# Two modulated transformer layers: differential attention, gated short convolution, gated feed-forward

A Trainium2 kernel in Tile, and a series of changes to it. Each change is traced through the code, then its result is given.

The kernel normalises and modulates 512 latent and 256 context tokens, runs eight heads of differential attention and a gated feed-forward, then a second layer with a gated three-tap convolution and another feed-forward. Most projections split each fp32 operand into an F32R high part and an F32R remainder and add three TensorE products in PSUM. In the head loop an agenda interleaves one head's transposes, scores and value products with the next head's QKV matmuls, or with the output projection during head 7. DMAs on the sync queue bring weights into `raw` tiles, ScalarE copies the high part, and VectorE or GpSimd subtracts to get the low part. Tile pools hold the on-chip data; Tile orders the engines by tile accesses, and `st`, `ap_` and `wk` later reuse the bytes of `aTp` and `aw`.

## The kernel

This version passes the check below.

~~~python
from contextlib import ExitStack
import concourse.bass as bass
import concourse.tile as tile
from concourse import mybir
from concourse._compat import with_exitstack
F32 = mybir.dt.float32
F32R = mybir.dt.float32r
AF = mybir.ActivationFunctionType
ALU = mybir.AluOpType
AX = mybir.AxisListType
PSUM = bass.MemoryType.PSUM
N_WARM = 60
P = 128
SEQ = 512
CTX = 256
TOK = SEQ + CTX
KT = 8
NH = 8
HD = 64
NT = TOK // P
LT = SEQ // P
NJ = 22
NJH = 11
EPS = 1e-6
LAM_INIT = 0.2
BIG = 2.5521177519070385e38
C_C = 0
C_ADAB = 16
C_NORM = C_ADAB + 96
C_CONV = C_NORM + 32
C_GAIN = C_CONV + 24
C_SUBLN = C_GAIN + 256
C_END = C_SUBLN + 1
@with_exitstack
def kernel_body(
    ctx: ExitStack,
    tc: tile.TileContext,
    xT: bass.AP,
    prm: bass.AP,
    crow: bass.AP,
    cst: bass.AP,
    trig: bass.AP,
    ada0: bass.AP,
    adaR: bass.AP,
    wqkv: bass.AP,
    wo: bass.AP,
    wo67: bass.AP,
    wgu: bass.AP,
    wd: bass.AP,
    win: bass.AP,
    wout_a: bass.AP,
    wout_b: bass.AP,
    out: bass.AP,
):
    nc = tc.nc
    def fp(ap):
        return ap.bitcast(F32)
    const = ctx.enter_context(tc.tile_pool(name="const", bufs=1))
    dram = ctx.enter_context(tc.tile_pool(name="dram", bufs=1, space=bass.MemoryType.DRAM))
    prm_sb = const.tile([P, C_END], F32, name="prm_sb")
    nc.sync.dma_start(out=prm_sb, in_=prm)
    cst_sb = const.tile([P, P + 2 + 8 * 32], F32, name="cst_sb")
    ident = cst_sb[:, 0:P]
    sel2 = cst_sb[:, P:P + 2]
    selh = cst_sb[:, P + 2:].rearrange("p (h m) -> p h m", h=NH)
    ones = const.tile([P, P], F32, name="ones")
    nc.vector.memset(ones, 1.0)
    nhalf = const.tile([P, 8], F32, name="nhalf")
    nc.vector.memset(nhalf, -0.5)
    epsc = const.tile([P, 1], F32, name="epsc")
    nc.vector.memset(epsc, EPS)
    mods = const.tile([P, 2, 6, KT], F32, name="mods")
    part = const.tile([P, 2, 2, 6, KT], F32, name="part")
    modc = const.tile([P, 2, KT], F32, name="modc")
    Gc = const.tile([P, 5, KT], F32, name="Gc")
    scrow = const.tile([P, 1024], F32, name="scrow")
    cosg = const.tile([P, LT, 2, HD], F32, name="cosg")
    sing = const.tile([P, LT, 2, HD], F32, name="sing")
    lam = const.tile([P, 4], F32, name="lam")
    subl = const.tile([P, 1], F32, name="subl")
    stat = const.tile([P, P], F32, name="stat")
    nc.vector.memset(stat, 0.0)
    adab = prm_sb[:, C_ADAB:C_ADAB + 96].rearrange("p (l s j) -> p l s j", l=2, s=6)
    normg = prm_sb[:, C_NORM:C_NORM + 32].rearrange("p (l w j) -> p l w j", l=2, w=2)
    convw = prm_sb[:, C_CONV:C_CONV + 24].rearrange("p (j k) -> p j k", k=3)
    gain = prm_sb[:, C_GAIN:C_GAIN + 256].rearrange("p (g d) -> p g d", g=4)
    rstack = ExitStack()
    stA = rstack.enter_context(tc.tile_pool(name="stA", bufs=5, side="right", reuse_waits="tile"))
    oTp = rstack.enter_context(tc.tile_pool(name="oTp", bufs=1, side="right", reuse_waits="tile"))
    oT = [oTp.tile([P, SEQ], F32, name=f"oT{h}", tag=f"oT{h}") for h in range(NH)]
    def stage_attn(src, ncols, tagn, lo_eng):
        raw = stA.tile([P, 768], F32, name=f"raw_{tagn}", tag="raw", bufs=3)
        nc.sync.dma_start(out=raw[:, :ncols], in_=src)
        hi = stA.tile([P, 768], F32R, name=f"hi_{tagn}", tag="hi", bufs=5)
        lo = stA.tile([P, 768], F32R, name=f"lo_{tagn}", tag="lo", bufs=5)
        nc.scalar.copy(out=hi[:, :ncols], in_=raw[:, :ncols])
        lo_eng.tensor_tensor(out=lo[:, :ncols], in0=raw[:, :ncols], in1=fp(hi)[:, :ncols], op=ALU.subtract)
        return hi, lo
    def ada_half(i, half, pool, tag, bufs):
        l, s, j = ada_list[i]
        raw = pool.tile([P, 512], F32, name=f"ada_{i}_{half}", tag=tag, bufs=bufs)
        nc.sync.dma_start(out=raw, in_=adaR[i, :, half * 512:(half + 1) * 512])
        nc.vector.scalar_tensor_tensor(
            out=raw, in0=raw, scalar=1.0, in1=scrow[:, half * 512:(half + 1) * 512],
            op0=ALU.mult, op1=ALU.mult, accum_out=part[:, half, l, s, j:j + 1])
    def ada_done(l, s):
        nc.vector.tensor_tensor(out=mods[:, l, s], in0=part[:, 0, l, s], in1=part[:, 1, l, s], op=ALU.add)
        nc.vector.tensor_tensor(out=mods[:, l, s], in0=mods[:, l, s], in1=adab[:, l, s], op=ALU.add)
    ada_list = [(0, s, j) for s in (2, 3, 4, 5) for j in range(KT)] + [(1, s, j) for s in range(6) for j in range(KT)]
    def gain_cols(dst, sc, l, w):
        nc.vector.scalar_tensor_tensor(out=dst, in0=sc, scalar=1.0, in1=normg[:, l, w], op0=ALU.add, op1=ALU.mult)
    xa = ctx.enter_context(tc.tile_pool(name="xa", bufs=1, reuse_waits="tile"))
    att = ExitStack()
    aTp = att.enter_context(tc.tile_pool(name="aTp", bufs=1, reuse_waits="tile"))
    aTh = [xa.tile([P, SEQ], F32R, name=f"aTh{k}", tag=f"xa{k}") for k in range(KT)]
    aCh = [aTp.tile([P, CTX], F32R, name=f"aCh{k}", tag=f"aCh{k}") for k in range(KT)]
    aTl = [aTp.tile([P, TOK], F32R, name=f"aTl{k}", tag=f"aTl{k}") for k in range(KT)]
    start = ExitStack()
    s0 = start.enter_context(tc.tile_pool(name="s0", bufs=1, reuse_waits="tile"))
    pq0 = start.enter_context(tc.tile_pool(name="pq0", bufs=1, space=PSUM, reuse_waits="tile"))
    xk = []
    for k in range(KT):
        t = s0.tile([P, TOK], F32, name=f"xk{k}", tag=f"xk{k}")
        nc.sync.dma_start(out=t, in_=xT[:, k])
        xk.append(t)
    nc.sync.dma_start(out=cst_sb, in_=cst)
    paux = pq0.tile([P, 512], F32, name="paux", tag="paux")
    pbc = pq0.tile([P, 512], F32, name="pbc", tag="pbc")
    pqkv0 = [pq0.tile([P, 512], F32, name=f"q0_{t}", tag=f"q0_{t}") for t in range(NT)]
    for i in range(N_WARM):
        nc.tensor.matmul(out=pqkv0[0][:, 0:P], lhsT=ones, rhs=ones, start=True, stop=True)
    c32 = s0.tile([P, KT, 32], F32, name="c32")
    nc.vector.memset(c32, 0.0)
    nc.scalar.activation(out=c32[:, :, 0:2], in_=prm_sb[:, C_C:C_C + 16].rearrange("p (k r) -> p k r", r=2), func=AF.Silu)
    ss = s0.tile([P, TOK], F32, name="ss")
    for k in range(KT):
        if k == 0:
            nc.scalar.activation(out=ss, in_=xk[k], func=AF.Square)
        else:
            sq = s0.tile([P, TOK], F32, name=f"sq{k}", tag="sq", bufs=2)
            nc.scalar.activation(out=sq, in_=xk[k], func=AF.Square)
            nc.vector.tensor_tensor(out=ss, in0=ss, in1=sq, op=ALU.add)
    def stats(ssum, ntile, ps_stat, pool, nm):
        for t in range(ntile):
            nc.tensor.matmul(out=ps_stat[:, 2 * t:2 * t + 2], lhsT=ssum[:, t * P:(t + 1) * P], rhs=ones[:, 0:2], start=True, stop=True)
        var = pool.tile([P, 8], F32, name=f"var_{nm}", tag="var")
        nc.vector.tensor_scalar(out=var[:, :ntile], in0=ps_stat[:, 0:2 * ntile].rearrange("p (t r) -> p t r", r=2)[:, :, 0],
                                scalar1=1.0 / 1024.0, scalar2=EPS, op0=ALU.mult, op1=ALU.add)
        rs = pool.tile([P, 8], F32, name=f"rs_{nm}", tag="rs")
        nc.gpsimd.tensor_tensor(out=rs[:, :ntile], in0=var[:, :ntile], in1=nhalf[:, :ntile], op=ALU.pow)
        dgs = []
        for t in range(ntile):
            dg = pool.tile([P, P], F32, name=f"dg_{nm}_{t}", tag="dg", bufs=2)
            nc.vector.tensor_scalar(out=dg, in0=ident, scalar1=rs[:, t:t + 1], scalar2=None, op0=ALU.mult)
            dgs.append(dg)
        return dgs
    def bcast(dgs, bc):
        for dg, o in zip(dgs, bc):
            nc.tensor.matmul(out=o, lhsT=ones, rhs=dg, start=True, stop=True)
    bcs = s0.tile([P, TOK], F32, name="bcs")
    for a, n, pb in ((0, 4, pbc), (4, 2, pqkv0[5])):
        for dg, t in zip(stats(ss[:, a * P:(a + n) * P], n, paux[:, 16 * a:], s0, f"x{a}"), range(n)):
            bcast([dg], [pb[:, t * P:(t + 1) * P]])
        nc.scalar.copy(out=bcs[:, a * P:(a + n) * P], in_=pb[:, 0:n * P])
    for k in range(KT):
        eng = nc.vector if k < 2 else nc.gpsimd
        eng.tensor_tensor(out=xk[k], in0=xk[k], in1=bcs, op=ALU.mult)
    def qkv_unit(h, i, lo_eng):
        return stage_attn(wqkv[h, :, 2 * i:2 * i + 2, :].rearrange("p k n -> p (k n)"), 768, f"w{h}_{i}", lo_eng)
    def qkv_mm(ps, t, kt, W):
        hi, lo = W
        off = (kt % 2) * 384
        n0, n1 = (0, 384) if t < LT else (128, 384)
        ah = aTh[kt][:, t * P:(t + 1) * P] if t < LT else aCh[kt][:, (t - LT) * P:(t - LT + 1) * P]
        al = aTl[kt][:, t * P:(t + 1) * P]
        o = ps[:, n0:n1]
        wh, wl = hi[:, off + n0:off + n1], lo[:, off + n0:off + n1]
        nc.tensor.matmul(out=o, lhsT=ah, rhs=wh, start=(kt == 0), stop=False)
        nc.tensor.matmul(out=o, lhsT=ah, rhs=wl, start=False, stop=False)
        nc.tensor.matmul(out=o, lhsT=al, rhs=wh, start=False, stop=(kt == KT - 1))
    def mod0(k):
        ad = s0.tile([P, KT, 256], F32, name=f"ad{k}", tag="ad", bufs=4)
        nc.sync.dma_start(out=ad, in_=ada0[k])
        pa = pq0.tile([P, 512], F32, name=f"pa{k}", tag="paux")
        for kk in range(KT):
            g = kk % 4
            nc.tensor.matmul(out=pa[32 * g:32 * g + 32, 0:256], lhsT=c32[:, kk, :], rhs=ad[:, kk, :], start=(kk < 4), stop=(kk >= 4))
        ps = s0.tile([P, 256], F32, name=f"pas{k}", tag="pas", bufs=2)
        nc.scalar.copy(out=ps, in_=pa[:, 0:256])
        pm = pq0.tile([P, 512], F32, name=f"pm{k}", tag="pbc")
        nc.tensor.matmul(out=pm[:, 0:2], lhsT=ps[:, 0:P], rhs=sel2, start=True, stop=True)
        nc.tensor.matmul(out=pm[:, 2:4], lhsT=ps[:, P:256], rhs=sel2, start=True, stop=True)
        pmv = pm[:, 0:4].rearrange("p (s r) -> p s r", r=2)
        nc.vector.tensor_tensor(out=mods[:, 0, 0:2, k], in0=pmv[:, :, 0], in1=adab[:, 0, 0:2, k], op=ALU.add)
        nc.vector.tensor_tensor(out=modc[:, :, k], in0=pmv[:, :, 1], in1=adab[:, 0, 0:2, k], op=ALU.add)
        nc.vector.tensor_scalar(out=Gc[:, 0, k:k + 1], in0=mods[:, 0, 1, k:k + 1], scalar1=1.0, scalar2=normg[:, 0, 0, k:k + 1], op0=ALU.add, op1=ALU.mult)
        nc.vector.tensor_scalar(out=Gc[:, 1, k:k + 1], in0=modc[:, 1, k:k + 1], scalar1=1.0, scalar2=normg[:, 0, 0, k:k + 1], op0=ALU.add, op1=ALU.mult)
        for (a, b, G, sh) in ((0, SEQ, Gc[:, 0, k:k + 1], mods[:, 0, 0, k:k + 1]), (SEQ, TOK, Gc[:, 1, k:k + 1], modc[:, 0, k:k + 1])):
            nc.vector.tensor_scalar(out=xk[k][:, a:b], in0=xk[k][:, a:b], scalar1=G, scalar2=sh, op0=ALU.mult, op1=ALU.add)
        for (a, b, hi) in ((0, SEQ, aTh[k]), (SEQ, TOK, aCh[k])):
            nc.scalar.copy(out=hi, in_=xk[k][:, a:b])
            nc.vector.tensor_tensor(out=aTl[k][:, a:b], in0=xk[k][:, a:b], in1=fp(hi), op=ALU.subtract)
    W0 = {}
    for k in range(KT + 1):
        if k < KT:
            mod0(k)
            if k % 2 == 0:
                W0[k // 2] = qkv_unit(0, k // 2, nc.vector)
        if k:
            for t in range(NT):
                qkv_mm(pqkv0[t], t, k - 1, W0[(k - 1) // 2])
    tl_sb = s0.tile([P, 12, HD], F32, name="tl_sb")
    nc.sync.dma_start(out=tl_sb, in_=trig)
    tr_sb = tl_sb[:, 0:8].rearrange("p (s t) d -> p s t d", s=2)
    lamv = tl_sb[:, 8:12]
    nc.sync.dma_start(out=scrow, in_=crow)
    nc.scalar.activation(out=scrow, in_=scrow, func=AF.Silu)
    nc.vector.tensor_scalar(out=gain[:, 0:2], in0=gain[:, 0:2], scalar1=HD ** -0.5, scalar2=None, op0=ALU.mult)
    for qk in range(2):
        nc.vector.tensor_tensor(out=cosg[:, :, qk], in0=tr_sb[:, 0],
                                in1=gain[:, 2 * qk].unsqueeze(1).broadcast_to([P, LT, HD]), op=ALU.mult)
        nc.vector.tensor_tensor(out=sing[:, :, qk], in0=tr_sb[:, 1],
                                in1=gain[:, 2 * qk + 1].unsqueeze(1).broadcast_to([P, LT, HD]), op=ALU.mult)
    nc.vector.tensor_scalar(out=subl, in0=prm_sb[:, C_SUBLN:C_SUBLN + 1], scalar1=1.0 - LAM_INIT, scalar2=None, op0=ALU.mult)
    gk_ctx = gain[:, 2]
    ltmp = s0.tile([P, HD], F32, name="ltmp")
    for i in range(2):
        nc.vector.scalar_tensor_tensor(out=ltmp, in0=lamv[:, 2 * i], scalar=1.0, in1=lamv[:, 2 * i + 1], op0=ALU.mult, op1=ALU.mult, accum_out=lam[:, i:i + 1])
    nc.scalar.activation(out=lam[:, 0:2], in_=lam[:, 0:2], func=AF.Exp)
    nc.vector.tensor_tensor(out=lam[:, 2:3], in0=lam[:, 1:2], in1=lam[:, 0:1], op=ALU.subtract)
    nc.vector.tensor_scalar(out=lam[:, 3:4], in0=lam[:, 2:3], scalar1=-LAM_INIT, scalar2=None, op0=ALU.add)
    neglam = lam[:, 3:4]
    start.close()
    aw = att.enter_context(tc.tile_pool(name="aw", bufs=2, reuse_waits="tile"))
    pp = ExitStack()
    pqk = pp.enter_context(tc.tile_pool(name="pqk", bufs=2, space=PSUM, reuse_waits="tile"))
    psc = pp.enter_context(tc.tile_pool(name="psc", bufs=2, space=PSUM, reuse_waits="tile"))
    ptr = pp.enter_context(tc.tile_pool(name="ptr", bufs=2, space=PSUM, reuse_waits="tile"))
    class Head:
        pass
    def new_head(h):
        o = Head()
        o.h = h
        o.Q = [aw.tile([P, SEQ], F32R, name=f"Q{m}_{h}", tag=f"Q{m}") for m in range(2)]
        o.KH = aw.tile([P, 2, TOK], F32R, name=f"KH_{h}", tag="KH")
        o.KL = aw.tile([P, 2, TOK], F32R, name=f"KL_{h}", tag="KL")
        o.vh = aw.tile([P, NT, P], F32R, name=f"vh_{h}", tag="vh")
        o.vl = aw.tile([P, NT, P], F32R, name=f"vl_{h}", tag="vl")
        o.qrp = None
        o.krp = [None] * 3
        o.AT = {}
        o.a = {}
        return o
    def qkv_post(o, t, ps):
        h = o.h
        lat = t < LT
        n0 = 0 if lat else 128
        ns = 4 if lat else 2
        sq = aw.tile([P, 256], F32, name=f"sq_{h}_{t}", tag="sq", bufs=1)
        nc.scalar.activation(out=sq[:, n0:256], in_=ps[:, n0:256], func=AF.Square)
        st = aw.tile([P, 8], F32, name=f"st_{h}_{t}", tag="st", bufs=2)
        nc.vector.tensor_reduce(out=st[:, 0:ns], in_=sq[:, n0:256].rearrange("p (s d) -> p s d", d=HD), axis=AX.X, op=ALU.add)
        nc.gpsimd.tensor_scalar(out=st[:, 0:ns], in0=st[:, 0:ns], scalar1=1.0 / HD, scalar2=EPS, op0=ALU.mult, op1=ALU.add)
        nc.gpsimd.tensor_tensor(out=st[:, 4:4 + ns], in0=st[:, 0:ns], in1=nhalf[:, 0:ns], op=ALU.pow)
        qn = aw.tile([P, 4, HD], F32, name=f"qn_{h}_{t}", tag="qn", bufs=2)
        nc.vector.tensor_tensor(out=qn[:, 4 - ns:4], in0=ps[:, n0:256].rearrange("p (s d) -> p s d", d=HD),
                                in1=st[:, 4:4 + ns].unsqueeze(2).broadcast_to([P, ns, HD]), op=ALU.mult)
        nc.scalar.copy(out=o.vh[:, t], in_=ps[:, 256:384])
        nc.vector.tensor_tensor(out=o.vl[:, t], in0=ps[:, 256:384], in1=fp(o.vh)[:, t], op=ALU.subtract)
        g = t // 2
        if o.krp[g] is None:
            o.krp[g] = aw.tile([P, 2, 2, 2, HD], F32, name=f"krp_{h}_{g}", tag="krp", bufs=2)
        krp = o.krp[g][:, t % 2]
        if lat:
            if o.qrp is None:
                o.qrp = aw.tile([P, LT, 2, HD], F32, name=f"qrp_{h}", tag="qrp", bufs=1)
            t2 = aw.tile([P, 4, HD], F32, name=f"t2_{h}_{t}", tag="t2", bufs=2)
            q5 = qn.rearrange("p (a m) (u d) -> p a m u d", a=2, u=2)
            t5 = t2.rearrange("p (a m) (u d) -> p a m u d", a=2, u=2)
            s5 = sing[:, t].rearrange("p a (u d) -> p a u d", u=2)
            for u in range(2):
                nc.vector.tensor_tensor(out=t5[:, :, :, u], in0=q5[:, :, :, 1 - u],
                                        in1=s5[:, :, u].unsqueeze(2).broadcast_to([P, 2, 2, 32]), op=ALU.mult)
            q4 = qn.rearrange("p (a m) d -> p a m d", a=2)
            nc.vector.tensor_tensor(out=q4, in0=q4, in1=cosg[:, t].unsqueeze(2).broadcast_to([P, 2, 2, HD]), op=ALU.mult)
            nc.gpsimd.tensor_tensor(out=o.qrp[:, t], in0=qn[:, 0:2], in1=t2[:, 0:2], op=ALU.add)
            nc.gpsimd.tensor_tensor(out=krp, in0=qn[:, 2:4].unsqueeze(2).broadcast_to([P, 2, 2, HD]),
                                    in1=t2[:, 2:4].unsqueeze(2).broadcast_to([P, 2, 2, HD]), op=ALU.add)
        else:
            for u in range(2):
                nc.vector.tensor_tensor(out=krp[:, :, u], in0=qn[:, 2:4], in1=gk_ctx.unsqueeze(1).broadcast_to([P, 2, HD]), op=ALU.mult)
    def trans_q(o):
        h = o.h
        p = ptr.tile([P, 512], F32, name=f"tq_{h}", tag="tr")
        for t in range(LT):
            nc.tensor.transpose(out=p[:, t * P:(t + 1) * P], in_=o.qrp[:, t].rearrange("p m d -> p (m d)"), identity=ident)
        for m in range(2):
            a, b = m * 64, 64 - m * 64
            nc.scalar.copy(out=o.Q[m][a:a + 64], in_=p[a:a + 64])
            nc.vector.tensor_tensor(out=o.Q[m][b:b + 64], in0=p[a:a + 64], in1=fp(o.Q[m])[a:a + 64], op=ALU.subtract)
    def trans_k(o, g):
        h = o.h
        p = ptr.tile([P, 2, 2, P], F32, name=f"tk_{h}_{g}", tag="tr")
        for m in range(2):
            for tt in range(2):
                nc.tensor.transpose(out=p[:, m, tt], in_=o.krp[g][:, tt, m].rearrange("p u d -> p (u d)"), identity=ident)
        pv = p.rearrange("p m t c -> p m (t c)")
        sl = slice(g * 256, (g + 1) * 256)
        nc.scalar.copy(out=o.KH[:, :, sl], in_=pv)
        nc.vector.tensor_tensor(out=o.KL[:, :, sl], in0=pv, in1=fp(o.KH)[:, :, sl], op=ALU.subtract)
    def scores(o, t):
        h = o.h
        e = []
        l = aw.tile([P, 8], F32, name=f"l_{h}_{t}", tag="l", bufs=2)
        for m in range(2):
            s = psc.tile([P, 2, 512], F32, name=f"s_{h}_{t}_{m}", tag="s")
            qs = o.Q[m][:, t * P:(t + 1) * P]
            for half in range(2):
                ks = slice(half * 384, (half + 1) * 384)
                nc.tensor.matmul(out=s[:, half, 0:384], lhsT=qs, rhs=o.KH[:, m, ks], start=True, stop=False)
                nc.tensor.matmul(out=s[:, half, 0:384], lhsT=qs, rhs=o.KL[:, m, ks], start=False, stop=True)
            nc.vector.tensor_reduce(out=l[:, m:m + 1], in_=s[:, :, 0:384], axis=AX.XY, op=ALU.max, negate=True)
            em = aw.tile([P, TOK], F32, name=f"e{m}_{h}_{t}", tag=f"e{m}", bufs=2 - m)
            nc.scalar.activation(out=em.rearrange("p (a b) -> p a b", a=2), in_=s[:, :, 0:384], func=AF.Exp,
                                 bias=l[:, m:m + 1], scale=1.0, accum_out=l[:, 2 + m:3 + m])
            e.append(em)
        nc.vector.reciprocal(out=l[:, 4:6], in_=l[:, 2:4])
        nc.vector.tensor_tensor(out=l[:, 6:7], in0=l[:, 5:6], in1=neglam, op=ALU.mult)
        nc.scalar.activation(out=e[1], in_=e[1], func=AF.Copy, scale=l[:, 6:7])
        nc.vector.scalar_tensor_tensor(out=e[0], in0=e[0], scalar=l[:, 4:5], in1=e[1], op0=ALU.mult, op1=ALU.add)
        return e[0]
    def trans_a(o, t, a):
        h = o.h
        half = t // 2
        if t % 2 == 0:
            o.ATh = aw.tile([P, NT, 256], F32R, name=f"ATh_{h}_{half}", tag="ATh")
            o.ATl = aw.tile([P, NT, 256], F32R, name=f"ATl_{h}_{half}", tag="ATl")
            o.AT[half] = (o.ATh, o.ATl)
        c0 = (t % 2) * P
        for g in range(2):
            p = ptr.tile([P, 3, P], F32, name=f"ta_{h}_{t}_{g}", tag="tr")
            for i in range(3):
                nc.tensor.transpose(out=p[:, i], in_=a[:, (3 * g + i) * P:(3 * g + i + 1) * P], identity=ident)
            hi = o.ATh[:, 3 * g:3 * g + 3, c0:c0 + P]
            nc.scalar.copy(out=hi, in_=p)
            nc.vector.tensor_tensor(out=o.ATl[:, 3 * g:3 * g + 3, c0:c0 + P], in0=p, in1=fp(o.ATh)[:, 3 * g:3 * g + 3, c0:c0 + P], op=ALU.subtract)
    def pv(o, half):
        h = o.h
        ATh, ATl = o.AT[half]
        p = ptr.tile([P, 256], F32, name=f"pv_{h}_{half}", tag="tr")
        for k in range(NT):
            nc.tensor.matmul(out=p, lhsT=o.vh[:, k], rhs=ATh[:, k], start=(k == 0), stop=False)
            nc.tensor.matmul(out=p, lhsT=o.vh[:, k], rhs=ATl[:, k], start=False, stop=False)
            nc.tensor.matmul(out=p, lhsT=o.vl[:, k], rhs=ATh[:, k], start=False, stop=(k == NT - 1))
        if half == 0:
            o.osq = aw.tile([P, SEQ], F32, name=f"osq_{h}", tag="osq", bufs=1)
        sl = slice(half * 256, half * 256 + 256)
        nc.scalar.activation(out=o.osq[:, sl], in_=p, func=AF.Square)
        nc.scalar.copy(out=oT[h][:, sl], in_=p)
        nc.vector.tensor_scalar(out=o.osq[:, sl], in0=o.osq[:, sl], scalar1=BIG, scalar2=None, op0=ALU.min)
        if half == 1:
            p2 = ptr.tile([P, P], F32, name=f"po_{h}", tag="tr")
            for g in range(4):
                nc.tensor.matmul(out=p2[32 * g:32 * g + 32, :], lhsT=selh[:, h], rhs=o.osq[:, g * P:(g + 1) * P], start=True, stop=True)
            nc.vector.tensor_tensor(out=stat, in0=p2, in1=stat, op=ALU.add)
    rst_dram = dram.tile([4, NH, P], F32, name="rst_dram")
    def o_rstd(b):
        t = stA.tile([P, 768], F32, name=f"or_{b}", tag="raw", bufs=3)
        r, m = t[:, 0:P], t[:, P:2 * P]
        nc.vector.tensor_scalar(out=r, in0=stat, scalar1=BIG, scalar2=None, op0=ALU.min)
        nc.scalar.activation(out=r, in_=r, func=AF.Sqrt, bias=epsc, scale=1.0 / P)
        nc.vector.reciprocal(out=m, in_=r)
        nc.vector.scalar_tensor_tensor(out=m, in0=stat, scalar=BIG, in1=m, op0=ALU.is_lt, op1=ALU.mult)
        return m
    def o_scale_dma(m, h0, h1):
        for g in range(4):
            nc.sync.dma_start(out=rst_dram[g, h0:h1], in_=m[32 * g + h0:32 * g + h1, :])
    def o_apply(k):
        bc = stA.tile([P, 768], F32, name=f"obc{k}", tag="raw", bufs=3)
        nc.sync.dma_start(out=bc[:, :SEQ].rearrange("p (g q) -> p g q", g=4), in_=rst_dram[:, k, :].partition_broadcast(P))
        nc.vector.scalar_tensor_tensor(out=oT[k], in0=oT[k], scalar=subl, in1=bc[:, :SEQ], op0=ALU.mult, op1=ALU.mult)
    def o_split(k, hi):
        pool, tag = (aw, f"Q{k}") if k < 2 else (oTp, f"oT{k - 2}")
        lo = pool.tile([P, SEQ], F32R, name=f"ol{k}", tag=tag)
        nc.scalar.copy(out=hi, in_=oT[k])
        nc.vector.tensor_tensor(out=lo, in0=oT[k], in1=fp(hi), op=ALU.subtract)
        oparts[k] = (hi, lo)
    oparts = {}
    n_ada = [0]
    def ada_some(n, pool, tag, bufs):
        for _ in range(n):
            if n_ada[0] < 2 * len(ada_list):
                i, half = divmod(n_ada[0], 2)
                ada_half(i, half, pool, tag, bufs)
                n_ada[0] += 1
                if half == 1 and ada_list[i][2] == KT - 1:
                    ada_done(ada_list[i][0], ada_list[i][1])
    ht = []
    def mm3(ps, W, c0, xh, xl, first, last):
        wh, wl = W[0][:, c0:c0 + P], W[1][:, c0:c0 + P]
        nc.tensor.matmul(out=ps, lhsT=wh, rhs=xh, start=first, stop=False)
        nc.tensor.matmul(out=ps, lhsT=wh, rhs=xl, start=False, stop=False)
        nc.tensor.matmul(out=ps, lhsT=wl, rhs=xh, start=False, stop=last)
    def fill_qkv(nxt, W, t):
        ps = pqk.tile([P, 512], F32, name=f"pq_{nxt.h}_{t}", tag="pq")
        for kt in range(KT):
            qkv_mm(ps, t, kt, W[kt // 2])
            if kt == 3:
                yield
        qkv_post(nxt, t, ps)
        yield
    def fill_wo(n):
        W = stage_attn(wo[n, :, 0:6].rearrange("p k m -> p (k m)"), 768, f"wo{n}", nc.vector)
        ps = pqk.tile([P, 512], F32, name=f"pw_{n}", tag="pq")
        for k in range(6):
            mm3(ps, W, k * P, *oparts[k], k == 0, k == 5)
            if k == 2:
                yield
        t = xa.tile([P, SEQ], F32, name=f"h{n}", tag=f"xa{n}")
        nc.sync.dma_start(out=t, in_=xT[:, n, 0:SEQ])
        nc.vector.scalar_tensor_tensor(out=t, in0=ps, scalar=mods[:, 0, 2, n:n + 1], in1=t, op0=ALU.mult, op1=ALU.add)
        ht.append(t)
        yield
    def sc(o, t):
        return lambda: o.a.__setitem__(t, scores(o, t))
    def ta(o, t):
        return lambda: trans_a(o, t, o.a[t])
    def events(o, base):
        h = o.h
        e = []
        if h == 0:
            e += [(4, lambda: trans_k(o, 0)), (4, lambda: trans_k(o, 1)), (5, lambda: trans_q(o)), (5, lambda: trans_k(o, 2))]
            off = 3
        else:
            e += [(0, lambda: trans_k(o, 1)), (0, lambda: trans_q(o)), (2, lambda: trans_k(o, 2))]
            off = 0
        if h < NH - 1:
            at = (3, 4, 6, 6, 8, 8, 10, 10, 11, 13)
        else:
            at = (3, 4, 5, 5, 6, 7, 8, 8, 9, 10)
        todo = (sc(o, 0), sc(o, 1), ta(o, 0), sc(o, 2), ta(o, 1), sc(o, 3), ta(o, 2), lambda: pv(o, 0), ta(o, 3), lambda: pv(o, 1))
        e += [(p + off, f) for p, f in zip(at, todo)]
        return [(base + p, f) for p, f in e]
    heads = [new_head(0)]
    for t in range(NT):
        qkv_post(heads[0], t, pqkv0[t])
    agenda = []
    for h in range(NH):
        o = heads[h]
        agenda += events(o, 12 * h)
        nxt = None
        if h + 1 < NH:
            nxt = new_head(h + 1)
            heads.append(nxt)
            W = [qkv_unit(h + 1, i, nc.vector if i == 2 else nc.gpsimd) for i in range(4)]
            agenda.append((12 * h + 7, lambda nxt=nxt: trans_k(nxt, 0)))
        if h == 6:
            def first_six(o=o):
                o_scale_dma(o_rstd(0), 0, 6)
            agenda.append((12 * h + 4, first_six))
            for k in range(6):
                agenda.append((12 * h + 6 + k // 2, lambda k=k: o_apply(k)))
            def hi3(k0, tag):
                t = aw.tile([P, 3, SEQ], F32R, name=f"oh{k0}", tag=tag)
                for i in range(3):
                    o_split(k0 + i, t[:, i])
            agenda.append((12 * h + 9, lambda: hi3(0, "KH")))
            agenda.append((12 * h + 10, lambda: hi3(3, "KL")))
        agenda.sort(key=lambda e: e[0])
        for slot in range(6 if h < NH - 1 else KT):
            g = fill_qkv(nxt, W, slot) if nxt is not None else fill_wo(slot)
            for half in range(2):
                while agenda and agenda[0][0] <= 12 * h + 2 * slot + half:
                    agenda.pop(0)[1]()
                next(g)
            if h < NH - 1:
                ada_some(1, stA, "raw", 3)
            else:
                ada_some(1 if slot < 6 else 0, stA, "raw", 3)
    assert not agenda
    m = o_rstd(1)
    oh67 = [stA.tile([P, 768], F32R, name=f"oh{k}", tag="raw", bufs=3)[:, 0:SEQ] for k in (6, 7)]
    for k in (6, 7):
        pb = ptr.tile([P, 512], F32, name=f"pob{k}", tag="tr")
        for g in range(4):
            r = 32 * g + k
            nc.tensor.matmul(out=pb[:, g * P:(g + 1) * P], lhsT=ident[:, r:r + 1].broadcast_to([P, P]), rhs=m, start=True, stop=True)
        nc.vector.scalar_tensor_tensor(out=oT[k], in0=oT[k], scalar=subl, in1=pb, op0=ALU.mult, op1=ALU.mult)
        o_split(k, oh67[k - 6])
    w67 = [stage_attn(wo67[:, 3 * i:min(3 * i + 3, KT)].rearrange("p n k m -> p (n k m)"), 768 if i < 2 else 512, f"w67_{i}", nc.vector) for i in range(3)]
    pp.close()
    att.close()
    HALVES = (slice(0, 256), slice(256, 512))
    FULL = slice(0, 512)
    ps8 = ctx.enter_context(tc.tile_pool(name="ps8", bufs=8, space=PSUM, reuse_waits="tile"))
    st = ctx.enter_context(tc.tile_pool(name="st", bufs=7, reuse_waits="tile"))
    ap_ = ctx.enter_context(tc.tile_pool(name="ap_", bufs=1, reuse_waits="tile"))
    wk = ctx.enter_context(tc.tile_pool(name="wk", bufs=2, reuse_waits="tile"))
    def stage(src, ncols, tagn):
        raw = st.tile([P, 1024], F32, name=f"sr_{tagn}", tag="raw", bufs=3)
        nc.sync.dma_start(out=raw[:, :ncols], in_=src)
        hi = st.tile([P, 1024], F32R, name=f"sh_{tagn}", tag="hi")
        lo = st.tile([P, 1024], F32R, name=f"sl_{tagn}", tag="lo")
        nc.scalar.copy(out=hi[:, :ncols], in_=raw[:, :ncols])
        nc.vector.tensor_tensor(out=lo[:, :ncols], in0=raw[:, :ncols], in1=fp(hi)[:, :ncols], op=ALU.subtract)
        return hi, lo
    def bank(nm):
        return ps8.tile([P, 512], F32, name=nm, tag="ps")
    ssum = {}
    def residual(n, ps, gcol, nm, s=FULL):
        h = ht[n][:, s]
        nc.vector.scalar_tensor_tensor(out=h, in0=ps, scalar=gcol[:, n:n + 1], in1=h, op0=ALU.mult, op1=ALU.add)
        if nm is None:
            return
        if nm not in ssum:
            ssum[nm] = wk.tile([P, SEQ], F32, name=f"ss_{nm}", tag="ss", bufs=1)
        if n == 0:
            nc.scalar.activation(out=ssum[nm][:, s], in_=h, func=AF.Square)
        else:
            sq = wk.tile([P, SEQ], F32, name=f"sq_{nm}_{n}_{s.start}", tag="sqn", bufs=2)
            nc.scalar.activation(out=sq[:, s], in_=h, func=AF.Square)
            nc.vector.tensor_tensor(out=ssum[nm][:, s], in0=ssum[nm][:, s], in1=sq[:, s], op=ALU.add)
    class Norm:
        def __init__(self, nm, G, sh):
            self.nm, self.G, self.sh = nm, G, sh
            self.xh = [ap_.tile([P, SEQ], F32R, name=f"xh_{nm}_{k}", tag=f"xh{k}") for k in range(KT)]
            self.xl = [ap_.tile([P, SEQ], F32R, name=f"xl_{nm}_{k}", tag=f"xl{k}") for k in range(KT)]
        def stats(self, i):
            self.dg = stats(ssum[self.nm][:, HALVES[i]], 2, bank(f"pst_{self.nm}{i}"), wk, f"{self.nm}{i}")
        def apply(self, i):
            s = HALVES[i]
            pb = bank(f"pb_{self.nm}{i}")
            bcast(self.dg, [pb[:, t * P:(t + 1) * P] for t in range(2)])
            for k in range(KT):
                u = wk.tile([P, 256], F32, name=f"u_{self.nm}_{i}_{k}", tag="u", bufs=3)
                sh = self.sh[:, k:k + 1]
                nc.vector.scalar_tensor_tensor(out=u, in0=ht[k][:, s], scalar=self.G[:, k:k + 1], in1=pb[:, 0:256], op0=ALU.mult, op1=ALU.mult)
                nc.scalar.activation(out=self.xh[k][:, s], in_=u, func=AF.Identity, bias=sh, scale=1.0)
                nc.vector.scalar_tensor_tensor(out=self.xl[k][:, s], in0=u, scalar=sh, in1=fp(self.xh[k])[:, s], op0=ALU.add, op1=ALU.subtract)
    def turn(last, norm):
        for f in last:
            f(0)
        mid = len(last) // 2
        for f in last[:mid]:
            f(1)
        norm.stats(0)
        for f in last[mid:]:
            f(1)
        norm.apply(0)
    def group(U, norm, nm):
        res = []
        for i, s in enumerate(HALVES):
            pss = [bank(f"pf_{nm}_{i}_{j}") for j in range(4)]
            for k in range(KT):
                for j in range(4):
                    mm3(pss[j][:, 0:256], U[j], k * P, norm.xh[k][:, s], norm.xl[k][:, s], k == 0, k == KT - 1)
                if i == 0 and k == 1:
                    norm.stats(1)
                if i == 0 and k == 3:
                    norm.apply(1)
            res.append(pss)
        return res
    gcol = mods[:, 0, 2]
    def wo_last(n):
        def f(i):
            W = w67[n // 3]
            ps = bank(f"pw67_{n}_{i}")
            for j in range(2):
                xh, xl = oparts[6 + j]
                mm3(ps[:, 0:256], W, ((n % 3) * 2 + j) * P, xh[:, HALVES[i]], xl[:, HALVES[i]], j == 0, j == 1)
            residual(n, ps[:, 0:256], gcol, "n0b", HALVES[i])
        return f
    gain_cols(Gc[:, 2], mods[:, 0, 4], 0, 1)
    norm = Norm("n0b", Gc[:, 2], mods[:, 0, 3])
    turn([wo_last(n) for n in range(KT)], norm)
    rstack.close()
    gp = ctx.enter_context(tc.tile_pool(name="gp", bufs=12, side="right", reuse_waits="tile"))
    def gate_tiles(nm):
        return gp.tile([P, SEQ], F32R, name=f"gh_{nm}", tag="gh"), gp.tile([P, SEQ], F32R, name=f"gl_{nm}", tag="gl")
    def gate(ps_g, ps_u, ab, nm, s=FULL):
        a, b = ab
        t = wk.tile([P, SEQ], F32, name=f"sl_{nm}_{s.start}", tag="silu", bufs=2)
        nc.scalar.activation(out=t[:, s], in_=ps_g, func=AF.Silu)
        nc.vector.tensor_tensor(out=t[:, s], in0=t[:, s], in1=ps_u, op=ALU.mult)
        nc.vector.tensor_copy(out=a[:, s], in_=t[:, s])
        nc.vector.tensor_tensor(out=b[:, s], in0=t[:, s], in1=fp(a)[:, s], op=ALU.subtract)
    def ffn(l, norm, gcol, ada_per, nxt):
        def unit(j, w):
            return stage(wgu[l, j, :, w].rearrange("p k m -> p (k m)"), 1024, f"gu{l}_{j}_{w}")
        for half in range(2):
            gs = []
            jj = 0
            if half == 0:
                U = [unit(i // 2, i % 2) for i in range(4)]
                res = group(U, norm, f"gu{l}")
                gs = [gate_tiles(f"{l}_{j}") for j in range(2)]
                for i, s in enumerate(HALVES):
                    for j in range(2):
                        gate(res[i][2 * j][:, 0:256], res[i][2 * j + 1][:, 0:256], gs[j], f"{l}_{j}", s)
                jj = 2
            while jj < NJH:
                j = half * NJH + jj
                pgu = []
                for w in range(2):
                    U = unit(j, w)
                    ps = bank(f"pg{l}_{j}_{w}")
                    for k in range(KT):
                        mm3(ps, U, k * P, norm.xh[k], norm.xl[k], k == 0, k == KT - 1)
                    pgu.append(ps)
                gs.append(gate_tiles(f"{l}_{j}"))
                gate(pgu[0], pgu[1], gs[-1], f"{l}_{j}")
                ada_some(ada_per, st, "raw", 3)
                jj += 1
            def down(n, s, W, nm):
                ps = bank(f"pd{l}_{half}_{n}_{s.start}")
                o = ps[:, 0:s.stop - s.start]
                for k in range(NJH):
                    w, kk = (W[0], k) if k < 6 else (W[1], k - 6)
                    mm3(o, w, kk * P, gs[k][0][:, s], gs[k][1][:, s], k == 0, k == NJH - 1)
                residual(n, o, gcol, nm, s)
            last = []
            for n in range(KT):
                W = (stage(wd[l, half, n, :, 0:6].rearrange("p k m -> p (k m)"), 768, f"d{l}_{half}_{n}a"),
                     stage(wd[l, half, n, :, 6:11].rearrange("p k m -> p (k m)"), 640, f"d{l}_{half}_{n}b"))
                if half and nxt is not None and n >= 6:
                    last.append(lambda i, n=n, W=W: down(n, HALVES[i], W, nxt.nm))
                else:
                    down(n, FULL, W, nxt.nm if half and nxt is not None else None)
                if half and nxt is None:
                    nc.sync.dma_start(out=out[n], in_=ht[n])
            if last:
                while n_ada[0] < 2 * len(ada_list):
                    ada_some(1, st, "raw", 3)
                gain_cols(Gc[:, 3], mods[:, 1, 1], 1, 0)
                gain_cols(Gc[:, 4], mods[:, 1, 4], 1, 1)
                turn(last, nxt)
    nxt = Norm("n1a", Gc[:, 3], mods[:, 1, 0])
    ffn(0, norm, mods[:, 0, 5], 5, nxt)
    norm = nxt
    zp = [ap_.tile([P, SEQ + 2], F32, name=f"z{i}", tag=f"z{i}") for i in range(2)]
    for z in zp:
        nc.vector.memset(z, 0.0)
    ys = []
    def conv_post(f, pr):
        z = zp[f % 2]
        parts = HALVES if any(isinstance(p, list) for p in pr.values()) else (FULL,)
        def view(s, w):
            p = pr[w]
            if isinstance(p, list):
                return p[s.start // 256][:, 0:256]
            return p[:, s]
        for s in parts:
            cs = wk.tile([P, SEQ], F32, name=f"cs_{f}_{s.start}", tag="silu", bufs=2)
            nc.scalar.copy(out=cs[:, s], in_=view(s, 1))
            nc.vector.tensor_tensor(out=z[:, s.start + 1:s.stop + 1], in0=cs[:, s], in1=view(s, 2), op=ALU.mult)
        y = wk.tile([P, SEQ], F32, name=f"y_{f}", tag="y", bufs=2)
        nc.vector.tensor_scalar(out=y, in0=z[:, 0:SEQ], scalar1=convw[:, f, 0:1], scalar2=None, op0=ALU.mult)
        for i in (1, 2):
            nc.vector.scalar_tensor_tensor(out=y, in0=z[:, i:i + SEQ], scalar=convw[:, f, i:i + 1], in1=y, op0=ALU.mult, op1=ALU.add)
        for s in parts:
            nc.vector.tensor_tensor(out=y[:, s], in0=y[:, s], in1=view(s, 0), op=ALU.mult)
        a = gp.tile([P, SEQ], F32R, name=f"yh_{f}", tag="gh")
        b = gp.tile([P, SEQ], F32R, name=f"yl_{f}", tag="gl")
        nc.scalar.copy(out=a, in_=y)
        nc.vector.tensor_tensor(out=b, in0=y, in1=fp(a), op=ALU.subtract)
        ys.append((a, b))
    def win_unit(f, w):
        return stage(win[f, :, w].rearrange("p k m -> p (k m)"), 1024, f"in{f}_{w}")
    first = [(0, 1), (0, 2), (0, 0), (1, 1)]
    res = group([win_unit(f, w) for f, w in first], norm, "in")
    pre = {fw: [res[0][j], res[1][j]] for j, fw in enumerate(first)}
    for f in range(KT):
        pr = {}
        for w in (1, 2, 0):
            if (f, w) in pre:
                pr[w] = pre[(f, w)]
                continue
            W = win_unit(f, w)
            pr[w] = bank(f"pi_{f}_{w}")
            for k in range(KT):
                mm3(pr[w], W, k * P, norm.xh[k], norm.xl[k], k == 0, k == KT - 1)
        conv_post(f, pr)
    gcol = mods[:, 1, 2]
    norm = Norm("n1b", Gc[:, 4], mods[:, 1, 3])
    pss = [bank(f"py_{n}") for n in range(4)]
    for k in range(KT):
        W = stage(wout_a[k], 512, f"ya{k}")
        for n in range(4):
            mm3(pss[n], W, n * P, ys[k][0], ys[k][1], k == 0, k == KT - 1)
    for n in range(4):
        residual(n, pss[n], gcol, norm.nm)
    def wout_n(n, W, s):
        ps = bank(f"py_{n}_{s.start}")
        o = ps[:, 0:s.stop - s.start]
        for k in range(KT):
            mm3(o, W, k * P, ys[k][0][:, s], ys[k][1][:, s], k == 0, k == KT - 1)
        residual(n, o, gcol, norm.nm, s)
    last = []
    for n in range(4, KT):
        W = stage(wout_b[n - 4].rearrange("p k m -> p (k m)"), 1024, f"yb{n}")
        if n < 6:
            wout_n(n, W, FULL)
        else:
            last.append(lambda i, n=n, W=W: wout_n(n, W, HALVES[i]))
    turn(last, norm)
    ffn(1, norm, mods[:, 1, 5], 0, None)
_INS = ["xT", "prm", "crow", "cst", "trig", "ada0", "adaR", "wqkv", "wo", "wo67", "wgu", "wd", "win", "wout_a", "wout_b"]
_OUTS = [((8, 128, 512), "float32")]
def _layout(i):
    import numpy as np
    perm = np.concatenate([np.arange(0, 16), np.arange(32, 48), np.arange(16, 32), np.arange(48, 64)])
    swap = np.concatenate([perm[32:], perm[:32]])
    def cols(v):
        return v.reshape(-1, P).T
    d = {}
    x, ctx = np.asarray(i["x"])[0], np.asarray(i["ctx"])[0]
    d["xT"] = np.concatenate([x, ctx], 0).T.reshape(KT, P, TOK).transpose(1, 0, 2)
    c, cc = np.asarray(i["c"])[0], np.asarray(i["c_ctx"])
    rep = lambda v: np.broadcast_to(v, (P, v.shape[-1]))
    ada_b = np.asarray(i["ada_b"])
    qg, kg = np.asarray(i["diff_q_norm"])[0], np.asarray(i["diff_k_norm"])[0]
    d["prm"] = np.concatenate(
        [np.stack([cols(c), cols(cc)], 2).reshape(P, 16), cols(ada_b.reshape(-1)),
         cols(np.stack([np.asarray(i["norm1"]), np.asarray(i["norm2"])], 1).reshape(-1)),
         np.asarray(i["sc_conv_w"])[0].T.reshape(KT, P, 3).transpose(1, 0, 2).reshape(P, 24),
         rep(qg[perm]), rep(qg[swap]), rep(kg[perm]), rep(kg[swap]),
         np.asarray(i["diff_subln"])[0].reshape(P, 1)], 1)
    d["crow"] = rep(c)
    sel2 = np.zeros((P, 2), np.float32)
    for g in range(4):
        for r in range(2):
            sel2[32 * g + r, r] = 1.0
    selh = np.zeros((P, NH, 32), np.float32)
    for h in range(NH):
        selh[:, h, h] = 1.0
    d["cst"] = np.concatenate([np.eye(P, dtype=np.float32), sel2, selh.reshape(P, -1)], 1)
    inv = np.float32(10000.0) ** (-np.arange(16, dtype=np.float32) / np.float32(16))
    tok = np.arange(SEQ)
    ar = (tok // 64).astype(np.float32)[:, None] * inv[None]
    ac = (tok % 64).astype(np.float32)[:, None] * inv[None]
    ang = np.concatenate([ar, ac, ar, ac], 1).astype(np.float32)
    sgn = np.concatenate([-np.ones(32), np.ones(32)]).astype(np.float32)
    tab = np.stack([np.cos(ang), np.sin(ang) * sgn], 0).astype(np.float32)
    lams = np.stack([rep(np.asarray(i["diff_lam_" + n])[0]) for n in ("q1", "k1", "q2", "k2")], 1)
    d["trig"] = np.concatenate([tab.reshape(8, P, HD).transpose(1, 0, 2), lams], 1)
    ada = np.asarray(i["ada_w"])
    a6 = ada.reshape(2, KT, P, 6, KT, P)
    d["ada0"] = a6[0][:, :, 0:2].transpose(3, 1, 0, 2, 4).reshape(KT, P, KT, 256)
    rows = ada.transpose(0, 2, 1).reshape(2, 6, KT, P, 1024)
    d["adaR"] = np.concatenate([rows[0, 2:].reshape(-1, P, 1024), rows[1].reshape(-1, P, 1024)], 0)
    w = np.asarray(i["diff_w_qkv"])[0]
    wq = w[:, 0:1024].reshape(1024, 2, NH, HD)[..., perm]
    wk = w[:, 1024:2048].reshape(1024, 2, NH, HD)[..., perm]
    wv = w[:, 2048:].reshape(1024, NH, P)
    pk = np.concatenate([wq[:, 0], wq[:, 1], wk[:, 0], wk[:, 1], wv], 2)
    d["wqkv"] = pk.reshape(KT, P, NH, 384).transpose(2, 1, 0, 3)
    def out_proj(m):
        m = m.reshape(KT, P, 1024)
        return m[:, :, 0:512], m[:, :, 512:].reshape(KT, P, 4, P).transpose(2, 1, 0, 3)
    d["wo"] = np.asarray(i["diff_w_o"])[0].reshape(KT, P, KT, P).transpose(2, 1, 0, 3)
    d["wo67"] = d["wo"][:, :, 6:8].transpose(1, 0, 2, 3)
    d["wout_a"], d["wout_b"] = out_proj(np.asarray(i["sc_w_out"])[0])
    d["wgu"] = np.asarray(i["ffn_w_gate_up"]).reshape(2, KT, P, 2, NJ, P).transpose(0, 4, 2, 3, 1, 5)
    d["wd"] = np.asarray(i["ffn_w_down"]).reshape(2, 2, NJH, P, KT, P).transpose(0, 1, 4, 3, 2, 5)
    d["win"] = np.asarray(i["sc_w_in"])[0].reshape(KT, P, 3, KT, P).transpose(3, 1, 2, 0, 4)
    return d
def kernel(**inputs):
    import numpy as _np
    import concourse.bacc as _bacc
    import concourse.tile as _tile
    from concourse import mybir as _mybir
    from concourse.bass_utils import run_bass_kernel_spmd as _run
    nc = _bacc.Bacc("TRN2", target_bir_lowering=False, num_devices=1)
    d = _layout(inputs)
    arrays, args = {}, []
    for name in _INS:
        a = _np.ascontiguousarray(d[name])
        arrays[f"in_{name}_dram"] = a
        args.append(nc.dram_tensor(f"in_{name}_dram", a.shape, _mybir.dt.from_np(a.dtype), kind="ExternalInput").ap())
    for i, (shape, dtype) in enumerate(_OUTS):
        dt = _mybir.dt.from_np(_np.dtype(dtype))
        args.append(nc.dram_tensor(f"out_{i}_dram", shape, dt, kind="ExternalOutput").ap())
    with _tile.TileContext(nc) as tc:
        kernel_body(tc, *args)
    r = _run(nc, [arrays], core_ids=[0])
    o = r.results[0]["out_0_dram"]
    return _np.ascontiguousarray(o.reshape(1024, 512).T).reshape(1, 512, 1024)
~~~

## The check

Each version is built for the chip and then run in the instruction-level simulator with its race detector on. The run must end, and the outputs must be finite and agree with the reference within bounds. A version can fail by a data race (a PSUM bank conflict among them), a semaphore race, a deadlock, NaN or inf, wrong values, a read of memory that it has not written, or a refusal by the build. The simulator fills memory that was never written with NaN and refuses most reads of bytes that still belong to an earlier tile. Tile gives a tile its slot at its first write; tiles of one tag take their slots in the order in which the code first writes them, while other ready work may be reordered; a deadlock over slots is found when the kernel is built.

## Change 1, to the kernel above

~~~diff
--- before.py
+++ after.py
@@ -87,7 +87,7 @@
     rstack = ExitStack()
     stA = rstack.enter_context(tc.tile_pool(name="stA", bufs=5, side="right", reuse_waits="tile"))
     oTp = rstack.enter_context(tc.tile_pool(name="oTp", bufs=1, side="right", reuse_waits="tile"))
-    oT = [oTp.tile([P, SEQ], F32, name=f"oT{h}", tag=f"oT{h}") for h in range(NH)]
+    oT = [oTp.tile([P, SEQ], F32R, name=f"oT{h}", tag=f"oT{h}") for h in range(NH)]
     def stage_attn(src, ncols, tagn, lo_eng):
         raw = stA.tile([P, 768], F32, name=f"raw_{tagn}", tag="raw", bufs=3)
         nc.sync.dma_start(out=raw[:, :ncols], in_=src)
@@ -112,8 +112,7 @@
     xa = ctx.enter_context(tc.tile_pool(name="xa", bufs=1, reuse_waits="tile"))
     att = ExitStack()
     aTp = att.enter_context(tc.tile_pool(name="aTp", bufs=1, reuse_waits="tile"))
-    aTh = [xa.tile([P, SEQ], F32R, name=f"aTh{k}", tag=f"xa{k}") for k in range(KT)]
-    aCh = [aTp.tile([P, CTX], F32R, name=f"aCh{k}", tag=f"aCh{k}") for k in range(KT)]
+    aTh = [xa.tile([P, TOK], F32R, name=f"aTh{k}", tag=f"xa{k}") for k in range(KT)]
     aTl = [aTp.tile([P, TOK], F32R, name=f"aTl{k}", tag=f"aTl{k}") for k in range(KT)]
     start = ExitStack()
     s0 = start.enter_context(tc.tile_pool(name="s0", bufs=1, reuse_waits="tile"))
@@ -171,13 +170,12 @@
         hi, lo = W
         off = (kt % 2) * 384
         n0, n1 = (0, 384) if t < LT else (128, 384)
-        ah = aTh[kt][:, t * P:(t + 1) * P] if t < LT else aCh[kt][:, (t - LT) * P:(t - LT + 1) * P]
-        al = aTl[kt][:, t * P:(t + 1) * P]
+        tok = slice(t * P, (t + 1) * P)
         o = ps[:, n0:n1]
         wh, wl = hi[:, off + n0:off + n1], lo[:, off + n0:off + n1]
-        nc.tensor.matmul(out=o, lhsT=ah, rhs=wh, start=(kt == 0), stop=False)
-        nc.tensor.matmul(out=o, lhsT=ah, rhs=wl, start=False, stop=False)
-        nc.tensor.matmul(out=o, lhsT=al, rhs=wh, start=False, stop=(kt == KT - 1))
+        nc.tensor.matmul(out=o, lhsT=aTh[kt][:, tok], rhs=wh, start=(kt == 0), stop=False)
+        nc.tensor.matmul(out=o, lhsT=aTh[kt][:, tok], rhs=wl, start=False, stop=False)
+        nc.tensor.matmul(out=o, lhsT=aTl[kt][:, tok], rhs=wh, start=False, stop=(kt == KT - 1))
     def mod0(k):
         ad = s0.tile([P, KT, 256], F32, name=f"ad{k}", tag="ad", bufs=4)
         nc.sync.dma_start(out=ad, in_=ada0[k])
@@ -197,9 +195,8 @@
         nc.vector.tensor_scalar(out=Gc[:, 1, k:k + 1], in0=modc[:, 1, k:k + 1], scalar1=1.0, scalar2=normg[:, 0, 0, k:k + 1], op0=ALU.add, op1=ALU.mult)
         for (a, b, G, sh) in ((0, SEQ, Gc[:, 0, k:k + 1], mods[:, 0, 0, k:k + 1]), (SEQ, TOK, Gc[:, 1, k:k + 1], modc[:, 0, k:k + 1])):
             nc.vector.tensor_scalar(out=xk[k][:, a:b], in0=xk[k][:, a:b], scalar1=G, scalar2=sh, op0=ALU.mult, op1=ALU.add)
-        for (a, b, hi) in ((0, SEQ, aTh[k]), (SEQ, TOK, aCh[k])):
-            nc.scalar.copy(out=hi, in_=xk[k][:, a:b])
-            nc.vector.tensor_tensor(out=aTl[k][:, a:b], in0=xk[k][:, a:b], in1=fp(hi), op=ALU.subtract)
+        nc.scalar.copy(out=aTh[k], in_=xk[k])
+        nc.vector.tensor_tensor(out=aTl[k], in0=xk[k], in1=fp(aTh[k]), op=ALU.subtract)
     W0 = {}
     for k in range(KT + 1):
         if k < KT:
@@ -356,7 +353,7 @@
             o.osq = aw.tile([P, SEQ], F32, name=f"osq_{h}", tag="osq", bufs=1)
         sl = slice(half * 256, half * 256 + 256)
         nc.scalar.activation(out=o.osq[:, sl], in_=p, func=AF.Square)
-        nc.scalar.copy(out=oT[h][:, sl], in_=p)
+        nc.scalar.copy(out=fp(oT[h])[:, sl], in_=p)
         nc.vector.tensor_scalar(out=o.osq[:, sl], in0=o.osq[:, sl], scalar1=BIG, scalar2=None, op0=ALU.min)
         if half == 1:
             p2 = ptr.tile([P, P], F32, name=f"po_{h}", tag="tr")
@@ -365,8 +362,8 @@
             nc.vector.tensor_tensor(out=stat, in0=p2, in1=stat, op=ALU.add)
     rst_dram = dram.tile([4, NH, P], F32, name="rst_dram")
     def o_rstd(b):
-        t = stA.tile([P, 768], F32, name=f"or_{b}", tag="raw", bufs=3)
-        r, m = t[:, 0:P], t[:, P:2 * P]
+        r = aw.tile([P, P], F32, name=f"or_{b}", tag="orr", bufs=1)
+        m = aw.tile([P, P], F32, name=f"om_{b}", tag="orm", bufs=1)
         nc.vector.tensor_scalar(out=r, in0=stat, scalar1=BIG, scalar2=None, op0=ALU.min)
         nc.scalar.activation(out=r, in_=r, func=AF.Sqrt, bias=epsc, scale=1.0 / P)
         nc.vector.reciprocal(out=m, in_=r)
@@ -378,13 +375,11 @@
     def o_apply(k):
         bc = stA.tile([P, 768], F32, name=f"obc{k}", tag="raw", bufs=3)
         nc.sync.dma_start(out=bc[:, :SEQ].rearrange("p (g q) -> p g q", g=4), in_=rst_dram[:, k, :].partition_broadcast(P))
-        nc.vector.scalar_tensor_tensor(out=oT[k], in0=oT[k], scalar=subl, in1=bc[:, :SEQ], op0=ALU.mult, op1=ALU.mult)
+        nc.vector.scalar_tensor_tensor(out=fp(oT[k]), in0=fp(oT[k]), scalar=subl, in1=bc[:, :SEQ], op0=ALU.mult, op1=ALU.mult)
     def o_split(k, hi):
-        pool, tag = (aw, f"Q{k}") if k < 2 else (oTp, f"oT{k - 2}")
-        lo = pool.tile([P, SEQ], F32R, name=f"ol{k}", tag=tag)
-        nc.scalar.copy(out=hi, in_=oT[k])
-        nc.vector.tensor_tensor(out=lo, in0=oT[k], in1=fp(hi), op=ALU.subtract)
-        oparts[k] = (hi, lo)
+        nc.scalar.copy(out=hi, in_=fp(oT[k]))
+        nc.vector.tensor_tensor(out=oT[k], in0=fp(oT[k]), in1=fp(hi), op=ALU.subtract)
+        oparts[k] = (hi, oT[k])
     oparts = {}
     n_ada = [0]
     def ada_some(n, pool, tag, bufs):
@@ -479,13 +474,13 @@
                 ada_some(1 if slot < 6 else 0, stA, "raw", 3)
     assert not agenda
     m = o_rstd(1)
-    oh67 = [stA.tile([P, 768], F32R, name=f"oh{k}", tag="raw", bufs=3)[:, 0:SEQ] for k in (6, 7)]
+    oh67 = [aw.tile([P, SEQ], F32R, name=f"oh{k}", tag=f"Q{k - 6}") for k in (6, 7)]
     for k in (6, 7):
         pb = ptr.tile([P, 512], F32, name=f"pob{k}", tag="tr")
         for g in range(4):
             r = 32 * g + k
             nc.tensor.matmul(out=pb[:, g * P:(g + 1) * P], lhsT=ident[:, r:r + 1].broadcast_to([P, P]), rhs=m, start=True, stop=True)
-        nc.vector.scalar_tensor_tensor(out=oT[k], in0=oT[k], scalar=subl, in1=pb, op0=ALU.mult, op1=ALU.mult)
+        nc.vector.scalar_tensor_tensor(out=fp(oT[k]), in0=fp(oT[k]), scalar=subl, in1=pb, op0=ALU.mult, op1=ALU.mult)
         o_split(k, oh67[k - 6])
     w67 = [stage_attn(wo67[:, 3 * i:min(3 * i + 3, KT)].rearrange("p n k m -> p (n k m)"), 768 if i < 2 else 512, f"w67_{i}", nc.vector) for i in range(3)]
     pp.close()
~~~

The change declares oT as F32R with fp views, merges aCh into a TOK-wide aTh, splits oT in place, and moves o_rstd's tiles and oh67 into aw. Two things are to be checked: whether the wider xa slots fit in SBUF beside stA, oTp, st, ap_ and wk, and whether the oh67 tiles keep their bytes until wo_last reads them after att.close().

`aTh` is now `[P, TOK]`, 768 × 4 bytes = 3 KB, so the eight `xa` slots take 24 KB, while `aTp` without `aCh` falls from 32 to 24 KB. In attention const 13.6875, xa 24, aTp 24, aw 91.125, stA 39 and oTp 16 make 207.8125 KB. The Trainium skill's SBUF page leaves about 208 KB of 224, so that phase fits.

`xa` is opened on `ctx` and survives `att.close()`; its slots stay 3 KB although `h{n}` needs 2. `rstack.close()` comes only after `turn`, so stA and oTp still hold 55 KB. With const 13.6875, xa 24, st 12 + 28 + 28 and ap_ 32 + 4.0625 the sum is 196.75 KB, leaving about 11.25. `wk` needs ss 2, sqn 4, var and rs 0.125, dg 1, u 3, silu 4 and y 4: 18.125 KB. It has no room.

The `oh67` tiles lie in `aw`, and `wo_last` reads them after `att.close()`. Their slots are a matter for the scheduler on leaving `TileContext`; pool space runs out earlier, while `kernel_body` is traced.

Verdict: the build refuses it.

Result: the version was refused by the build.

~~~text
ValueError: Not enough space for pool "wk" with 18.125 kb per partition, max_allocated=0 in MemoryType.SB. There was 11.09375 kb per partition left
  Pool allocated at kernel.py:493
  line 779, in kernel: kernel_body(tc, *args)
~~~

## Change 2, to the kernel above

~~~diff
--- before.py
+++ after.py
@@ -356,7 +356,7 @@
             o.osq = aw.tile([P, SEQ], F32, name=f"osq_{h}", tag="osq", bufs=1)
         sl = slice(half * 256, half * 256 + 256)
         nc.scalar.activation(out=o.osq[:, sl], in_=p, func=AF.Square)
-        nc.scalar.copy(out=oT[h][:, sl], in_=p)
+        nc.scalar.copy(out=fp(oT[h])[:, sl], in_=p)
         nc.vector.tensor_scalar(out=o.osq[:, sl], in0=o.osq[:, sl], scalar1=BIG, scalar2=None, op0=ALU.min)
         if half == 1:
             p2 = ptr.tile([P, P], F32, name=f"po_{h}", tag="tr")
@@ -365,8 +365,8 @@
             nc.vector.tensor_tensor(out=stat, in0=p2, in1=stat, op=ALU.add)
     rst_dram = dram.tile([4, NH, P], F32, name="rst_dram")
     def o_rstd(b):
-        t = stA.tile([P, 768], F32, name=f"or_{b}", tag="raw", bufs=3)
-        r, m = t[:, 0:P], t[:, P:2 * P]
+        r = aw.tile([P, P], F32, name=f"or_{b}", tag="orr", bufs=1)
+        m = aw.tile([P, P], F32, name=f"om_{b}", tag="orm", bufs=1)
         nc.vector.tensor_scalar(out=r, in0=stat, scalar1=BIG, scalar2=None, op0=ALU.min)
         nc.scalar.activation(out=r, in_=r, func=AF.Sqrt, bias=epsc, scale=1.0 / P)
         nc.vector.reciprocal(out=m, in_=r)
~~~

The change gives o_rstd two single-buffered aw tiles, orr and orm, in place of one raw tile from stA, and writes oT through fp in pv. Two things are to be checked: whether aw with the two added tags fits in SBUF beside const, xa, aTp, stA and oTp, and whether om_0 is fully read by o_scale_dma before om_1 takes the orm slot.

`orr` and `orm` are `[P, P]` F32 tiles of 512 bytes with one buffer each, 1 KB together. The other tags of `aw` are Q0 and Q1 8 KB, KH and KL 24, vh and vl 12, ATh and ATl 24, e0 and e1 9, sq, qn, t2, qrp, krp and osq 13, st and l 0.125. That makes 91.125. With const 13.6875, xa 16, aTp 32, stA 39 and oTp 16 the sum is 207.8125 KB. The Trainium skill's SBUF page gives 224 less 16 of descriptor scratch, about 208, so the pools fit.

`om_0` is read by the four DMAs of `o_scale_dma(o_rstd(0), 0, 6)`. `om_1` is first written by `nc.vector.reciprocal(out=m, in_=r)` after the head loop. Its tag has one slot, released when every access of `om_0` is done, those four reads last. They stand earlier in the code and need nothing that waits for `om_1`, so no circle forms. Eight matmuls into `pob6` and `pob7` read `om_1` before `att.close()`. In `pv`, `fp` of an F32 tile stays F32.

Verdict: it passes the check.

Result: the version passed the check.

## Change 3, on top of change 2

~~~diff
--- before.py
+++ after.py
@@ -112,8 +112,7 @@
     xa = ctx.enter_context(tc.tile_pool(name="xa", bufs=1, reuse_waits="tile"))
     att = ExitStack()
     aTp = att.enter_context(tc.tile_pool(name="aTp", bufs=1, reuse_waits="tile"))
-    aTh = [xa.tile([P, SEQ], F32R, name=f"aTh{k}", tag=f"xa{k}") for k in range(KT)]
-    aCh = [aTp.tile([P, CTX], F32R, name=f"aCh{k}", tag=f"aCh{k}") for k in range(KT)]
+    aTh = [xa.tile([P, TOK], F32R, name=f"aTh{k}", tag=f"xa{k}") for k in range(KT)]
     aTl = [aTp.tile([P, TOK], F32R, name=f"aTl{k}", tag=f"aTl{k}") for k in range(KT)]
     start = ExitStack()
     s0 = start.enter_context(tc.tile_pool(name="s0", bufs=1, reuse_waits="tile"))
@@ -171,13 +170,12 @@
         hi, lo = W
         off = (kt % 2) * 384
         n0, n1 = (0, 384) if t < LT else (128, 384)
-        ah = aTh[kt][:, t * P:(t + 1) * P] if t < LT else aCh[kt][:, (t - LT) * P:(t - LT + 1) * P]
-        al = aTl[kt][:, t * P:(t + 1) * P]
+        tok = slice(t * P, (t + 1) * P)
         o = ps[:, n0:n1]
         wh, wl = hi[:, off + n0:off + n1], lo[:, off + n0:off + n1]
-        nc.tensor.matmul(out=o, lhsT=ah, rhs=wh, start=(kt == 0), stop=False)
-        nc.tensor.matmul(out=o, lhsT=ah, rhs=wl, start=False, stop=False)
-        nc.tensor.matmul(out=o, lhsT=al, rhs=wh, start=False, stop=(kt == KT - 1))
+        nc.tensor.matmul(out=o, lhsT=aTh[kt][:, tok], rhs=wh, start=(kt == 0), stop=False)
+        nc.tensor.matmul(out=o, lhsT=aTh[kt][:, tok], rhs=wl, start=False, stop=False)
+        nc.tensor.matmul(out=o, lhsT=aTl[kt][:, tok], rhs=wh, start=False, stop=(kt == KT - 1))
     def mod0(k):
         ad = s0.tile([P, KT, 256], F32, name=f"ad{k}", tag="ad", bufs=4)
         nc.sync.dma_start(out=ad, in_=ada0[k])
@@ -197,9 +195,8 @@
         nc.vector.tensor_scalar(out=Gc[:, 1, k:k + 1], in0=modc[:, 1, k:k + 1], scalar1=1.0, scalar2=normg[:, 0, 0, k:k + 1], op0=ALU.add, op1=ALU.mult)
         for (a, b, G, sh) in ((0, SEQ, Gc[:, 0, k:k + 1], mods[:, 0, 0, k:k + 1]), (SEQ, TOK, Gc[:, 1, k:k + 1], modc[:, 0, k:k + 1])):
             nc.vector.tensor_scalar(out=xk[k][:, a:b], in0=xk[k][:, a:b], scalar1=G, scalar2=sh, op0=ALU.mult, op1=ALU.add)
-        for (a, b, hi) in ((0, SEQ, aTh[k]), (SEQ, TOK, aCh[k])):
-            nc.scalar.copy(out=hi, in_=xk[k][:, a:b])
-            nc.vector.tensor_tensor(out=aTl[k][:, a:b], in0=xk[k][:, a:b], in1=fp(hi), op=ALU.subtract)
+        nc.scalar.copy(out=aTh[k], in_=xk[k])
+        nc.vector.tensor_tensor(out=aTl[k], in0=xk[k], in1=fp(aTh[k]), op=ALU.subtract)
     W0 = {}
     for k in range(KT + 1):
         if k < KT:
@@ -378,13 +375,11 @@
     def o_apply(k):
         bc = stA.tile([P, 768], F32, name=f"obc{k}", tag="raw", bufs=3)
         nc.sync.dma_start(out=bc[:, :SEQ].rearrange("p (g q) -> p g q", g=4), in_=rst_dram[:, k, :].partition_broadcast(P))
-        nc.vector.scalar_tensor_tensor(out=oT[k], in0=oT[k], scalar=subl, in1=bc[:, :SEQ], op0=ALU.mult, op1=ALU.mult)
+        nc.vector.scalar_tensor_tensor(out=fp(oT[k]), in0=fp(oT[k]), scalar=subl, in1=bc[:, :SEQ], op0=ALU.mult, op1=ALU.mult)
     def o_split(k, hi):
-        pool, tag = (aw, f"Q{k}") if k < 2 else (oTp, f"oT{k - 2}")
-        lo = pool.tile([P, SEQ], F32R, name=f"ol{k}", tag=tag)
-        nc.scalar.copy(out=hi, in_=oT[k])
-        nc.vector.tensor_tensor(out=lo, in0=oT[k], in1=fp(hi), op=ALU.subtract)
-        oparts[k] = (hi, lo)
+        nc.scalar.copy(out=hi, in_=fp(oT[k]))
+        nc.vector.tensor_tensor(out=oT[k], in0=fp(oT[k]), in1=fp(hi), op=ALU.subtract)
+        oparts[k] = (hi, oT[k])
     oparts = {}
     n_ada = [0]
     def ada_some(n, pool, tag, bufs):
@@ -479,13 +474,13 @@
                 ada_some(1 if slot < 6 else 0, stA, "raw", 3)
     assert not agenda
     m = o_rstd(1)
-    oh67 = [stA.tile([P, 768], F32R, name=f"oh{k}", tag="raw", bufs=3)[:, 0:SEQ] for k in (6, 7)]
+    oh67 = [aw.tile([P, SEQ], F32R, name=f"oh{k}", tag=f"Q{k - 6}") for k in (6, 7)]
     for k in (6, 7):
         pb = ptr.tile([P, 512], F32, name=f"pob{k}", tag="tr")
         for g in range(4):
             r = 32 * g + k
             nc.tensor.matmul(out=pb[:, g * P:(g + 1) * P], lhsT=ident[:, r:r + 1].broadcast_to([P, P]), rhs=m, start=True, stop=True)
-        nc.vector.scalar_tensor_tensor(out=oT[k], in0=oT[k], scalar=subl, in1=pb, op0=ALU.mult, op1=ALU.mult)
+        nc.vector.scalar_tensor_tensor(out=fp(oT[k]), in0=fp(oT[k]), scalar=subl, in1=pb, op0=ALU.mult, op1=ALU.mult)
         o_split(k, oh67[k - 6])
     w67 = [stage_attn(wo67[:, 3 * i:min(3 * i + 3, KT)].rearrange("p n k m -> p (n k m)"), 768 if i < 2 else 512, f"w67_{i}", nc.vector) for i in range(3)]
     pp.close()
~~~

The change merges aCh into a TOK-wide aTh, makes o_split write the low part into oT[k], and allocates oh67 from aw under Q0 and Q1. Two things are to be checked: whether oT[k], as declared, is a legal rhs in mm3 beside the F32R weights, and whether the oh67 tiles keep their bytes until wo_last reads them after att.close().

`oT` is declared `oTp.tile([P, SEQ], F32, ...)`, a line the diff leaves alone, and `fp` of it is F32 again. `o_split` now ends in `oparts[k] = (hi, oT[k])`, so the low part is an F32 tile; in the version it starts from it was `ol{k}`, an F32R tile. `fill_wo` hands the pair to `mm3` as `xh` and `xl`, with `W` from `stage_attn`, both of whose parts are F32R.

The first matmul of `mm3` pairs `wh` with `xh`, F32R with F32R. The second, `nc.tensor.matmul(out=ps, lhsT=wh, rhs=xl, start=False, stop=False)`, pairs F32R with F32. A matmul with such an operand takes both in one dtype, so the build refuses it at k = 0 of `fill_wo(0)`.

The `oh67` lines stand after the head loop and are not reached. Nor is a second fault: with xa at 24 KB, const, st, ap_, stA and oTp bring the sum to 196.75 of about 208 KB, and `wk`, opened after the loop, needs 18.125.

Verdict: the build refuses it.

Result: the version was refused by the build.

~~~text
AssertionError: matmul: lhsT has dtype dt.float32r and rhs dt.float32; when either input is float32 or float32r both must have the same dtype (the compiler back end fails NEFF generation with NCC_IBIR034 "Mixing of 32-bit and non-32-bit Matmult inputs not supported"); tensor_copy one operand into a tile of the other's dtype
  line 779, in kernel: kernel_body(tc, *args)
  line 470, in kernel_body: next(g)
  line 411, in fill_wo: mm3(ps, W, k * P, *oparts[k], k == 0, k == 5)
  line 397, in mm3: nc.tensor.matmul(out=ps, lhsT=wh, rhs=xl, start=False, stop=False)
~~~
